# A change to a kernel

A Trainium2 kernel in raw Bass. Each change is traced through the code before it is run; then its result is given, and at the end why.

## The inputs

From the reference program:

~~~python
D_MODEL = 2048
BATCH = 1
SEQ = 512
DEPTH = 1
DEC_BATCH = 8
DEC_SEQ = 8
PAST_LEN = 4096
PAGE_SIZE = 128
A_HEAD = 64
A_WIDTH = D_MODEL // 2
A_HEADS = A_WIDTH // A_HEAD
A_DECAY_LORA = 64
A_ICL_LORA = 64
A_GATE_LORA = 160
A_GN_EPS = 64e-5
B_HEADS = 8
B_QK_HEAD = (D_MODEL // 2) // B_HEADS
B_V_HEAD = 2 * B_QK_HEAD
B_QK_WIDTH = B_HEADS * B_QK_HEAD
B_V_WIDTH = B_HEADS * B_V_HEAD
RET_CHUNK = 128
ROT_BASE = 10000.0
N_KEYS = 128
N_EXPERTS = N_KEYS * N_KEYS
PEER_HEADS = 8
PEER_QDIM = 256
PEER_TOPK = 16
PEER_BLOCK = 128
NORM_EPS = 1e-6
SHIFT_W = 3 * A_WIDTH + A_DECAY_LORA + A_ICL_LORA + A_GATE_LORA
A_SPLITS = [A_WIDTH, 2 * A_WIDTH, 3 * A_WIDTH, 3 * A_WIDTH + A_DECAY_LORA,
            3 * A_WIDTH + A_DECAY_LORA + A_ICL_LORA]
IN_SPLITS = [SHIFT_W, SHIFT_W + B_QK_WIDTH, SHIFT_W + 2 * B_QK_WIDTH,
             SHIFT_W + 2 * B_QK_WIDTH + B_V_WIDTH, SHIFT_W + 2 * B_QK_WIDTH + 2 * B_V_WIDTH]
IN_W = IN_SPLITS[-1] + 2 * D_MODEL
def setup_inputs(seed: int = 0) -> dict:
    key = jax.random.key(seed)
    ks = jax.random.split(key, 32)
    def nrm(k, shape, scale):
        return jax.random.normal(k, shape, F32) * scale
    L = DEPTH
    return {
        'x_prompt': nrm(ks[0], (BATCH, SEQ, D_MODEL), 1.0),
        'x_sample': nrm(ks[1], (DEC_BATCH, DEC_SEQ, D_MODEL), 1.0),
        'state_shift': nrm(ks[2], (L, DEC_BATCH, SHIFT_W), 1.0),
        'state_wkv': nrm(ks[3], (L, DEC_BATCH, A_HEADS, A_HEAD, A_HEAD), 0.3),
        'state_ret': nrm(ks[4], (L, DEC_BATCH, B_HEADS, B_QK_HEAD, B_V_HEAD), 0.3),
        'norm1': 1.0 + nrm(ks[5], (L, D_MODEL), 0.02),
        'w_in': nrm(ks[6], (L, D_MODEL, IN_W), D_MODEL ** -0.5),
        'mu_shift': jax.random.uniform(ks[7], (L, SHIFT_W), F32),
        'w0': jax.random.uniform(ks[8], (L, A_WIDTH), F32, -4.0, 1.0),
        'w_w2': nrm(ks[9], (L, A_DECAY_LORA, A_WIDTH), 0.1 * A_DECAY_LORA ** -0.5),
        'a0': nrm(ks[10], (L, A_WIDTH), 0.1),
        'w_a2': nrm(ks[11], (L, A_ICL_LORA, A_WIDTH), 0.1 * A_ICL_LORA ** -0.5),
        'w_g2': nrm(ks[12], (L, A_GATE_LORA, A_WIDTH), A_GATE_LORA ** -0.5),
        'k_k': 0.85 + nrm(ks[13], (L, A_WIDTH), 0.05),
        'k_a': 1.0 + nrm(ks[14], (L, A_WIDTH), 0.05),
        'r_k': nrm(ks[15], (L, A_WIDTH), 0.1),
        'lnx_w': 1.0 + nrm(ks[16], (L, A_WIDTH), 0.02),
        'lnx_b': nrm(ks[17], (L, A_WIDTH), 0.02),
        'w_pa': nrm(ks[18], (L, A_WIDTH, D_MODEL), A_WIDTH ** -0.5),
        'w_pb': nrm(ks[19], (L, B_V_WIDTH, D_MODEL), B_V_WIDTH ** -0.5),
        'w_out': nrm(ks[20], (L, D_MODEL, D_MODEL), D_MODEL ** -0.5),
        'norm2': 1.0 + nrm(ks[21], (L, D_MODEL), 0.02),
        'peer_wq': nrm(ks[22], (L, D_MODEL, PEER_HEADS * PEER_QDIM), D_MODEL ** -0.5),
        'peer_keys': nrm(ks[23], (L, PEER_HEADS, 2, N_KEYS, PEER_QDIM // 2), (PEER_QDIM // 2) ** -0.5),
        'peer_u': nrm(ks[24], (L, N_EXPERTS, D_MODEL), D_MODEL ** -0.5),
        'peer_v': nrm(ks[25], (L, N_EXPERTS, D_MODEL), PEER_HEADS ** -0.5),
        'norm_f': 1.0 + nrm(ks[26], (D_MODEL,), 0.02),
    }
def setup_inputs(seed=0):
    import zlib
    import numpy as np
    out = dict(_drawn_inputs(seed))
    spreads = {}
    factors = {'w_w2': 6.602, 'lnx_w': 10.471, 'lnx_b': 10.995, 'norm_f': 24.264, 'norm2': 9.109}
    for name, (base, spread) in spreads.items():
        noise = np.random.default_rng([zlib.crc32(name.encode()), seed]).standard_normal(out[name].shape)
        drawn = base * np.exp(spread * noise) if base else spread * noise
        out[name] = jnp.asarray(drawn.astype(out[name].dtype))
    for name, factor in factors.items():
        out[name] = (out[name] * factor).astype(out[name].dtype)
    return out
~~~

## The kernel

This version passes the check below. Parts that the changes do not touch are left out, as marked.

~~~python
from contextlib import ExitStack
import numpy as np
# ... lines 3 to 8 stand in the diff
AX = mybir.AxisListType
P = 128
D = 2048
DC = D // P
TP = 512
NSEQ, LSEQ = 8, 8
TS = NSEQ * LSEQ
T = TP + TS
HT = T // 2
HEAD = 64
PAIRS = 8
C = 64
NCH = T // C
GRP = 3
PAST = 4096
PH = 8
NK = 128
# ... lines 26 to 32 stand in the diff
NRC = TP // RC
VH = 256
ROWS = 128
RET_CON = T + RC + TS + 3 + NSEQ
DECAY = float(np.exp(-0.5))
EPS = 1e-6
GN_EPS = 64e-5
class Steps:
    def __init__(self, sem, names):
        self.sem, self.names, self.n = sem, {x: k + 1 for k, x in enumerate(names)}, len(names)
        self.told = 0
    def ahead(self, eng):
        eng.sem_inc(self.sem, self.n)
    def of(self, i, name, back=0):
        return (i + (1 - back)) * self.n + self.names[name]
    def last(self, i, names):
        return (i + 1) * self.n + max(self.names[x] for x in names)
    def step(self, name):
        assert self.names[name] == self.told % self.n + 1, (name, self.told)
        self.told += 1
        return self.sem
def halves(ap):
    return ap.rearrange("p (a b) -> p a b", a=2)
def project(pe, out, weight, act, k=DC):
    for c in range(k):
        for h in range(2):
# ... lines 59 to 65 stand in the diff
        ss = ctx.enter_context(nc.semaphore(tag + "_summed"))
        ms = ctx.enter_context(nc.semaphore(tag + "_mean"))
# ... lines 68 to 73 stand in the diff
        @block.sync
        def _(sp):
            if load is not None:
                for q in range(4):
                    sp.dma_start(src[:, 4 * q:4 * q + 4, :], load[:, 4 * q:4 * q + 4, :]).then_inc(ld, 16)
            if store is not None:
                for q in range(4):
                    sp.wait_ge(dn, 4 * q + 4)
                    sp.dma_start(store[:, 4 * q:4 * q + 4, :], dst[:, 4 * q:4 * q + 4, :]).then_inc(st, 16)
                sp.wait_ge(st, 64)
        @block.scalar
        def _(act):
            for c in range(DC):
                if load is not None:
                    act.wait_ge(ld, 64)
                act.activation(dst[:, c, :], src[:, c, :], ACT.Square).then_inc(sq, 1)
            act.wait_ge(ms, 1)
# ... lines 91 to 96 stand in the diff
                pe.wait_ge(sq, c + 1)
                for h in range(2):
                    last = pe.matmul(pz[:, h, :], K.ones[:, :], dst[:, c, h * HT:(h + 1) * HT],
                                     start=(c == 0), stop=(c == DC - 1))
            last.then_inc(ss, 1)
        @block.vector
        def _(dve):
            dve.wait_ge(ss, 1)
            dve.tensor_scalar(halves(rstd[:, :]), pz, 1.0 / D, EPS, ALU.mult, ALU.add).then_inc(ms, 1)
            dve.wait_ge(rs, 1)
# ... lines 107 to 112 stand in the diff
        ("F2", "f", "F", "B", None, None),
        ("f4", "B", "A", "E", None, None),
        ("F4", "A", "B", "H", "J", None),
        ("D1", "G", "IF", "L", None, None),
        ("f8", "H", "E", None, "A", None),
        ("D2", "J", "A", "B", None, None),
# ... lines 119 to 124 left out
        ("Z", "J", "B", "Z", None, None),
    ]
def rwkv_stage(nc, K, a):
    with ExitStack() as ctx:
        def sb(name, shape):
            return ctx.enter_context(nc.sbuf_tensor("rwkv_" + name, shape, F32))
        def sem(name):
            return ctx.enter_context(nc.semaphore("rwkv_" + name))
# ... lines 133 to 137 left out
        s0 = sb("s0", [P, NSEQ, HEAD])
# ... lines 139 to 151 left out
        rs, ks, vs = sb("rs", [P, T]), sb("ks", [P, T]), sb("vs", [P, T])
# ... lines 153 to 159 left out
        low = sb("low", [P, NCH, P])
# ... lines 161 to 179 left out
        pe_s = Steps(sem("tensor"), ["r", "k", "v", "w", "a", "g", "ss", "bon"]
                     + [f"{x}{c}" for c in range(NCH) for x in "xt"] + inv + chain
                     + ["sR", "s8", "sY", "sU", "sV", "sS", "yT"])
        v_s = Steps(sem("vector"), ["sh_r", "sh_k", "ksq", "sh_v", "cse", "max", "rp", "b", "pq"]
# ... lines 184 to 188 left out
        a_s = Steps(sem("scalar"), ["ev_r", "ev_k", "ev_v", "sg", "at", "gg", "rkk", "exp"]
# ... lines 190 to 192 left out
        p_s = Steps(sem("pool"), ["in_r", "in_k", "out_r", "in_v", "out_k", "out_v", "bp", "kp", "vp"])
        consts = sem("consts")
        lw = sem("lora_weights")
        wt = [sem("tile_" + x) for x in "rkv"]
        small = sem("small_weights")
        stored = sem("stored")
# ... lines 199 to 206 left out
        Z = [K.ps[:, 0:2, 0:HT], K.ps[:, 2:4, 0:HT]]
        X = [K.ps[:, 4 + b, :] for b in range(4)]
# ... lines 209 to 211 left out
        def evacuate(act, z, src, n=P):
# ... lines 213 to 237 left out
        def _(sp):
            sp.dma_start(lora_w, a["w_lora"]).then_inc(lw, 16)
            for dst, src in ((par, "w_par"), (lmu, "lora_mu"), (shin, "shift_in"), (one0, "c_one0"),
                             (mask, "c_mask"), (moff, "c_moff"), (mlow, "c_mlow"), (mseq, "c_mseq"),
                             (blk, "c_blk"), (sel, "c_sel")):
                sp.dma_start(dst[:], a[src]).then_inc(consts, 16)
            sp.wait_ge(lz, 3)
            with sp.Fori(0, PAIRS) as i:
                for t, x in enumerate("rkv"):
                    sp.wait_ge(pe_s.sem, pe_s.of(i, x, 1))
                    sp.dma_start(ring[:, t, :, :], a["w_rkv"][i, t]).then_inc(wt[t], 16)
# ... lines 249 to 252 left out
                sp.dma_start(s0[:, :, :], a["wkv_in"][i]).then_inc(small, 16)
        @block.gpsimd
        def _(pool):
# ... lines 256 to 275 left out
            with pool.Fori(0, PAIRS) as i:
# ... lines 277 to 311 left out
                pad("v", vs, None).then_inc(p_s.step("vp"), 1)
                pool.drain()
        @block.scalar
        def _(act):
            a_s.ahead(act)
            act.sem_inc(stored, 48)
            for t, n in ((0, P), (1, P), (2, 32)):
# ... lines 319 to 323 left out
                evacuate(act, zx[:, t % 2, :], Z[t % 2], n).then_inc(lev, 1)
# ... lines 325 to 328 left out
            with act.Fori(0, PAIRS) as i:
                for x, z, slot in (("r", 0, 0), ("k", 1, 1), ("v", 0, 0)):
# ... lines 331 to 338 left out
                    evacuate(act, zx[:, slot, :], Z[z]).then_inc(a_s.step("ev_" + x), 1)
                act.wait_ge(pe_s.sem, pe_s.of(i, "w"))
                act.wait_ge(v_s.sem, v_s.of(i, "oa", 1))
                act.activation(halves(sg[:, :]), Z[1], ACT.Sigmoid, bias=par[:, i, 3:4]).then_inc(a_s.step("sg"), 1)
                act.wait_ge(pe_s.sem, pe_s.of(i, "a"))
                act.activation(halves(at[:, :]), Z[0], ACT.Sigmoid, bias=par[:, i, 4:5]).then_inc(a_s.step("at"), 1)
                act.wait_ge(pe_s.sem, pe_s.of(i, "g"))
                act.copy(halves(gg[:, :]), Z[1]).then_inc(a_s.step("gg"), 1)
# ... lines 347 to 354 left out
                for c in range(NCH):
                    act.wait_ge(v_s.sem, v_s.of(i, f"mt{c}"))
                    act.copy(tok[:, c, :], X[2 + c % 2][:, P:P + 320]).then_inc(a_s.step(f"tv{c}"), 1)
                for g, cc in enumerate(groups):
                    for n, (name, _, _, to, _, _) in enumerate(plan):
                        if to:
                            act.wait_ge(pe_s.sem, pe_s.of(i, f"{g}_{name}"))
                            dst = zz[:, cc[0]:cc[-1] + 1, :] if to == "Z" else mats[to][:, :, :]
                            src = X[(g * len(plan) + n) % 4][:, 0:GRP * P].rearrange("p (a b) -> p a b", a=GRP)
                            act.copy(dst, src).then_inc(a_s.step(f"{g}_{name}"), 1)
                for c in range(NCH - 1):
                    act.wait_ge(pe_s.sem, pe_s.of(i, f"Y{c}"))
                    act.copy(yy[:, c, :], X[2][:, 0:HEAD]).then_inc(a_s.step(f"Y{c}"), 1)
# ... lines 368 to 372 left out
                act.dma_start(K.oa[i], oo[:, :]).then_inc(stored, 16)
                act.dma_start(a["wkv_out"][i, :, 0, :], st[:, 0, :]).then_inc(stored, 16)
                act.dma_start(a["wkv_out"][i, :, 1:1 + NSEQ, :], so[:, :, :]).then_inc(stored, 16)
# ... lines 376 to 378 left out
            act.wait_ge(stored, 48 * PAIRS + 48)
        @block.tensor
        def _(pe):
# ... lines 382 to 394 left out
            with pe.Fori(0, PAIRS) as i:
                for t, (x, z) in enumerate((("r", 0), ("k", 1), ("v", 0))):
                    pe.wait_ge(wt[t], 16 * i + 16)
# ... lines 398 to 516 left out
        def _(dve):
# ... lines 518 to 525 left out
            with dve.Fori(0, PAIRS) as i:
# ... lines 527 to 571 left out
                for c in range(NCH):
                    kind = c // (NCH - 1)
# ... lines 574 to 584 left out
                for g, cc in enumerate(groups):
# ... lines 586 to 589 left out
                    for n, (name, _, _, to, plus, minus) in enumerate(plan):
                        if plus or minus:
                            src = X[(g * len(plan) + n) % 4][:, 0:GRP * P].rearrange("p (a b) -> p a b", a=GRP)
                            if to:
                                src = mats[to][:, :, :]
# ... lines 595 to 677 left out
def ret_stage(nc, K, a):
    with ExitStack() as ctx:
        def sb(name, shape):
            return ctx.enter_context(nc.sbuf_tensor("ret_" + name, shape, F32))
        def sem(name):
            return ctx.enter_context(nc.semaphore("ret_" + name))
# ... lines 684 to 695 left out
        ot, o2, gate, ob = (sb(x, [P, 2, T]) for x in ("ot", "o2", "gate", "ob"))
# ... lines 697 to 699 left out
        kdec, gc, gs, kdecs = con[:, o:o + 1], con[:, o + 1:o + 2], con[:, o + 2:o + 3], con[0:TS, o + 3:o + 3 + NSEQ]
        NT = NRC + 1
        pe_s = Steps(sem("tensor"), ["q", "k"] + [f"v{c}" for c in range(NT)] + ["swq", "swk", "g0", "g1"]
                     + [f"s{c}" for c in range(NT)] + [x for c in range(NRC) for x in (f"o{c}", f"R{c}")]
                     + [f"o{NRC}"] + [f"RS{p}" for p in range(4)] + ["ss"])
        v_s = Steps(sem("vector"), ["q", "k"] + [f"s{c}" for c in range(NT)] + [f"R{c}" for c in range(NRC)]
                    + [f"RS{p}" for p in range(4)] + ["ms", "ob"])
        a_s = Steps(sem("scalar"), ["q", "k"] + [f"v{c}" for c in range(NT)] + ["g0", "g1"]
                    + [f"o{c}" for c in range(NT)] + ["sq", "rstd"])
        wts = [sem("w_" + x) for x in ("q", "k", "g0", "g1")]
        wvs, cons, consts, r0s, stored = sem("w_v"), sem("head_consts"), sem("consts"), sem("state_in"), sem("stored")
        Z = [K.ps[:, 0:2, 0:HT], K.ps[:, 2:4, 0:HT]]
        X = [K.ps[:, 4 + b, :] for b in range(4)]
# ... lines 713 to 716 left out
        def _(sp):
            for dst, src in ((cos, "c_cos"), (sin, "c_sin"), (perm, "c_perm")):
                sp.dma_start(dst[:, :], a[src]).then_inc(consts, 16)
# ... lines 720 to 730 left out
        def _(pe):
            pe_s.ahead(pe)
            pe.wait_ge(consts, 48)
            with pe.Fori(0, HB) as i:
                def matrix(x, z):
                    t = ("q", "k", "g0", "g1").index(x)
                    pe.wait_ge(wts[t], 16 * i + 16)
                    project(pe, Z[z], w4[:, t, :, :], K.hn).then_inc(pe_s.step(x), 1)
# ... lines 739 to 766 left out
                for c in range(NRC):
                    pe.wait_ge(v_s.sem, v_s.of(i, f"R{c - 1}" if c else f"s{NRC}"))
# ... lines 769 to 775 left out
                    pe.matmul(X[1][:, 0:VH], kd[:, c, :], vt[:, c, :], start=True, stop=True)\
                        .then_inc(pe_s.step(f"R{c}"), 1)
# ... lines 778 to 787 left out
                for p in range(4):
                    pe.wait_ge(v_s.sem, v_s.of(i, f"R{NRC - 1}" if p < 3 else "RS0"))
# ... lines 790 to 800 left out
        def _(act):
            a_s.ahead(act)
            act.sem_inc(stored, 48)
            with act.Fori(0, HB) as i:
                act.wait_ge(pe_s.sem, pe_s.of(i, "q"))
                act.copy(halves(qr[:, :]), Z[0]).then_inc(a_s.step("q"), 1)
                act.wait_ge(pe_s.sem, pe_s.of(i, "k"))
                act.activation(halves(kr[:, :]), Z[1], ACT.Copy, scale=float(P) ** -0.5).then_inc(a_s.step("k"), 1)
                for c in range(NT):
                    n = RC if c < NRC else TS
                    act.wait_ge(pe_s.sem, pe_s.of(i, f"v{c}"))
                    act.copy(vt[0:n, c, :], X[c % 2][0:n, 0:VH]).then_inc(a_s.step(f"v{c}"), 1)
                for h in range(2):
# ... lines 814 to 816 left out
                    act.activation(halves(gate[:, h, :]), Z[h], ACT.Silu).then_inc(a_s.step(f"g{h}"), 1)
# ... lines 818 to 829 left out
                act.dma_start(K.ob[i], ob[:, :, :]).then_inc(stored, 16)
                act.dma_start(a["ret_out"][i, :, 0, :], rst[:, NRC % 2, :]).then_inc(stored, 16)
                act.dma_start(a["ret_out"][i, :, 1:1 + NSEQ, :], rout[:, :, :]).then_inc(stored, 16)
            act.wait_ge(stored, 48 * HB + 48)
        @block.vector
        def _(dve):
            v_s.ahead(dve)
            dve.wait_ge(consts, 48)
            with dve.Fori(0, HB) as i:
# ... lines 839 to 861 left out
                dve.wait_ge(stored, 48 * i + 48)
                for c in range(NRC):
                    dve.wait_ge(pe_s.sem, pe_s.of(i, f"R{c}"))
# ... lines 865 to 869 left out
                    last.then_inc(v_s.step(f"R{c}"), 1)
# ... lines 871 to 885 left out
def merge_stage(nc, K, a, m):
    with ExitStack() as ctx:
        def sb(name, shape):
            return ctx.enter_context(nc.sbuf_tensor("mrg_" + name, shape, F32))
        def sem(name):
            return ctx.enter_context(nc.semaphore("mrg_" + name))
        oa, ob = sb("oa", [P, PAIRS, T]), sb("ob", [P, HB * 2, T])
        KT = {"ga": DC, "gb": DC, "pa": PAIRS, "pb": 2 * HB}
# ... lines 894 to 897 left out
        pe_s = Steps(sem("tensor"), list(KT))
        v_s = Steps(sem("vector"), ["a", "m"])
        a_s = Steps(sem("scalar"), ["ga", "gb"])
        wt = {x: sem("w_" + x) for x in KT}
        loaded = sem("loaded")
        block = ctx.enter_context(nc.Block())
        @block.sync
        def _(sp):
            with sp.Fori(0, DC) as i:
                for x in KT:
                    sp.wait_ge(pe_s.sem, pe_s.of(i, x, 1))
                    sp.dma_start(w[x][:, :, :], a["w_" + x][i]).then_inc(wt[x], 16)
        @block.gpsimd
        def _(pool):
            pool.dma_start(oa[:, :, :], K.oa.rearrange("i p t -> p i t")).then_inc(loaded, 16)
            pool.dma_start(ob[:, :, :].rearrange("p (i h) t -> p i h t", h=2),
                           K.ob.rearrange("i p h t -> p i h t")).then_inc(loaded, 16)
        @block.tensor
        def _(pe):
            pe_s.ahead(pe)
            with pe.Fori(0, DC) as i:
                for x in KT:
                    pe.wait_ge(wt[x], 16 * i + 16)
                    if x in ("ga", "gb"):
                        pe.wait_ge(a_s.sem, a_s.of(i, x, 1))
                    else:
                        pe.wait_ge(loaded, 32)
                        pe.wait_ge(v_s.sem, v_s.of(i, "a" if x == "pa" else "m", 1))
                    project(pe, banks[x], w[x], acts[x], KT[x]).then_inc(pe_s.step(x), 1)
        @block.scalar
        def _(act):
            a_s.ahead(act)
            with act.Fori(0, DC) as i:
                for x, s in (("ga", sa), ("gb", s2)):
                    act.wait_ge(pe_s.sem, pe_s.of(i, x))
                    act.wait_ge(v_s.sem, v_s.of(i, "m", 1))
                    act.activation(halves(s[:, :]), banks[x], ACT.Sigmoid).then_inc(a_s.step(x), 1)
# ... lines 935 to 947 left out
def out_stage(nc, K, a, m, x1):
    with ExitStack() as ctx:
        def sem(name):
            return ctx.enter_context(nc.semaphore("out_" + name))
        w = ctx.enter_context(nc.sbuf_tensor("out_w", [P, 2, DC, P], F32))
        pe_s, v_s = Steps(sem("tensor"), ["0", "1"]), Steps(sem("vector"), ["0", "1"])
        wt, loaded = [sem("w0"), sem("w1")], sem("loaded")
        block = ctx.enter_context(nc.Block())
        @block.sync
        def _(sp):
            with sp.Fori(0, DC // 2) as i:
                for u in range(2):
                    sp.wait_ge(pe_s.sem, pe_s.of(i, str(u), 1))
                    sp.dma_start(w[:, u, :, :], a["w_out"][2 * i + u]).then_inc(wt[u], 16)
        @block.scalar
        def _(act):
            act.dma_start(x1[:, :, :], a["x"]).then_inc(loaded, 16)
        @block.tensor
        def _(pe):
            pe_s.ahead(pe)
            with pe.Fori(0, DC // 2) as i:
                for u in range(2):
                    pe.wait_ge(wt[u], 16 * i + 16)
                    pe.wait_ge(v_s.sem, v_s.of(i, str(u), 1))
                    project(pe, K.ps[:, 2 * u:2 * u + 2, 0:HT], w[:, u, :, :], m).then_inc(pe_s.step(str(u)), 1)
        @block.vector
        def _(dve):
            v_s.ahead(dve)
            dve.wait_ge(loaded, 16)
            with dve.Fori(0, DC // 2) as i:
                for u in range(2):
                    dve.wait_ge(pe_s.sem, pe_s.of(i, str(u)))
                    x = halves(x1[:, 2 * i + u, :])
                    dve.tensor_tensor(x, x, K.ps[:, 2 * u:2 * u + 2, 0:HT], ALU.add).then_inc(v_s.step(str(u)), 1)
def route_stage(nc, K, a, top_v, top_i):
    with ExitStack() as ctx:
        def sb(name, shape, dt=F32):
# ... lines 985 to 1008 stand in the diff
        @block.tensor
        def _(pe):
            pe_s.ahead(pe)
# ... lines 1012 to 1020 stand in the diff
                        m = P if n < NTT - 1 else TS
                        last = pe.matmul(K.ps[0:m, 4 + 2 * u + n // 4, NK * (n % 4):NK * (n % 4) + NK],
                                         qt[:, u, P * n:P * n + m], keys[:, 2 * i + u, :], start=True, stop=True)
                    last.then_inc(pe_s.step(f"s{u}"), 1)
        @block.scalar
        def _(act):
            a_s.ahead(act)
# ... lines 1028 to 1033 stand in the diff
                    act.wait_ge(pe_s.sem, pe_s.of(i, f"s{u}"))
                    act.wait_ge(v_s.sem, v_s.of(i, str(u), 1))
                    act.copy(sc[:, u, 0:4, :], K.ps[:, 4 + 2 * u, :].rearrange("p (n k) -> p n k", n=4))
                    act.copy(sc[0:TS, u, 4, :], K.ps[0:TS, 5 + 2 * u, 0:NK]).then_inc(a_s.step(f"s{u}"), 1)
        @block.vector
# ... lines 1039 to 1044 stand in the diff
                    for n in range(NTT):
                        dve.max(val[:, n, 0:8], sc[:, u, n, :])
                    dve.drain()
                    for n in range(NTT):
                        dve.max_index(idx[:, n, 0:8], val[:, n, 0:8], sc[:, u, n, :])
                        dve.match_replace(s2[:, n, :], val[:, n, 0:8], sc[:, u, n, :], LEAST)
                    dve.drain()
                    for n in range(NTT):
                        dve.max(val[:, n, 8:16], s2[:, n, :])
                    dve.drain()
                    for n in range(NTT):
                        dve.max_index(idx[:, n, 8:16], val[:, n, 8:16], s2[:, n, :])
                    dve.drain()
                    dve.tensor_copy(top_v[:, :, 2 * i + u, :], val[:, :, :])
                    dve.tensor_copy(top_i[:, :, 2 * i + u, :], idx[:, :, :]).then_inc(v_s.step(str(u)), 1)
                    dve.drain()
def pick_stage(nc, K, a, top_v, top_i, slots):
    with ExitStack() as ctx:
        def sb(name, shape, dt=F32):
            return ctx.enter_context(nc.sbuf_tensor("pk_" + name, shape, dt))
        def sem(name):
            return ctx.enter_context(nc.semaphore("pk_" + name))
        cand, cand2, eq = (sb(x, [P, PH, TOPK * TOPK]) for x in ("cand", "cand2", "eq"))
        flat, pos = sb("flat", [P, PH, TOPK], U32), sb("pos", [P, 2, PH, TOPK], U32)
        posf, best = sb("posf", [P, 2, PH, TOPK]), sb("best", [P, PH, TOPK])
        ids = sb("ids", [P, 3, PH, TOPK])
        total = sb("total", [P, PH])
        iota = sb("iota", [P, TOPK])
        pe_s, a_s = Steps(sem("tensor"), ["t"]), Steps(sem("scalar"), ["e", "t"])
        v_s = Steps(sem("vector"), ["d", "ids"])
        loaded = sem("iota_in")
        block = ctx.enter_context(nc.Block())
        @block.sync
        def _(sp):
            sp.dma_start(iota[:, :], a["c_iota"][:, 0:TOPK]).then_inc(loaded, 16)
        @block.vector
        def _(dve):
            v_s.ahead(dve)
            dve.wait_ge(loaded, 16)
            with dve.Fori(0, NTT) as i:
# ... lines 1085 to 1101 left out
                gate = ids[:, 2, :, :]
# ... lines 1103 to 1130 left out
        def _(act):
            a_s.ahead(act)
            with act.Fori(0, NTT) as i:
# ... lines 1134 to 1136 left out
                act.copy(slots[:, :, bass.ds(P * i, P)], K.ps[:, 0, 0:3 * P].rearrange("p (s t) -> p s t", s=3))\
                    .then_inc(a_s.step("t"), 1)
        @block.tensor
        def _(pe):
            pe_s.ahead(pe)
            with pe.Fori(0, NTT) as i:
                pe.wait_ge(v_s.sem, v_s.of(i, "ids"))
                pe.wait_ge(a_s.sem, a_s.of(i, "t", 1))
                for s in range(3):
                    last = pe.transpose(K.ps[:, 0, P * s:P * s + P], ids[:, s, :, :].rearrange("p h k -> p (h k)"),
                                        K.ident[:, :])
                last.then_inc(pe_s.step("t"), 1)
def gates_stage(nc, K, a, slots):
    with ExitStack() as ctx:
        def sb(name, shape):
            return ctx.enter_context(nc.sbuf_tensor("gt_" + name, shape, F32))
        def sem(name):
            return ctx.enter_context(nc.semaphore("gt_" + name))
        iota = sb("iota", [P, P])
        rows, cols = sb("rows", [P, 16, P]), sb("cols", [P, 16, P])
        stage = sb("stage", [P, 2, ROWS, TC])
        Q = ["0", "1", "2", "3"]
        pe_s, a_s = Steps(sem("tensor"), Q), Steps(sem("scalar"), Q)
        v_s = Steps(sem("vector"), Q)
        loaded, stored = sem("iota_in"), [sem("stored0"), sem("stored1")]
        PER = TC // 16
        NST = T // TC // 2
        block = ctx.enter_context(nc.Block())
        @block.sync
        def _(sp):
            sp.dma_start(iota[:, :], a["c_iota"]).then_inc(loaded, 16)
            for b in range(2):
                sp.sem_inc(stored[b], 16)
# ... lines 1170 to 1177 stand in the diff
            with eng.Fori(0, NST) as s:
                for b in range(2):
                    with eng.Fori(0, PER) as q:
                        body((2 * s + b) * PER + q, s, b, q)
        @block.vector
        def _(dve):
            v_s.ahead(dve)
            dve.wait_ge(loaded, 16)
            def body(i, s, b, q):
                for g in range(4):
                    dve.wait_ge(pe_s.sem, pe_s.of(i, Q[g], 1))
                    for t in range(4 * g, 4 * g + 4):
                        at = bass.ds(16 * i + t, 1)
                        dve.tensor_scalar(cols[:, t, :], iota[:, :], slots[:, 1, at], None, ALU.is_equal)
                        last = dve.tensor_scalar(rows[:, t, :], iota[:, :], slots[:, 0, at], slots[:, 2, at],
                                                 ALU.is_equal, ALU.mult)
                    last.then_inc(v_s.step(Q[g]), 1)
            turns(dve, body)
        @block.tensor
        def _(pe):
            pe_s.ahead(pe)
            def body(i, s, b, q):
                for g in range(4):
                    pe.wait_ge(v_s.sem, v_s.of(i, Q[g]))
                    pe.wait_ge(a_s.sem, a_s.of(i, Q[g], 1))
                    for t in range(4):
                        last = pe.matmul(K.ps[:, g, P * t:P * t + P], cols[:, 4 * g + t, :], rows[:, 4 * g + t, :],
                                         start=True, stop=True)
                    last.then_inc(pe_s.step(Q[g]), 1)
            turns(pe, body)
        @block.scalar
        def _(act):
            a_s.ahead(act)
            def body(i, s, b, q):
                act.wait_ge(stored[b], 16 * s + 16)
                for g in range(4):
                    act.wait_ge(pe_s.sem, pe_s.of(i, Q[g]))
                    act.copy(stage[:, b, :, bass.ds(16 * q + 4 * g, 4)].rearrange("p i t -> p t i"),
# ... lines 1216 to 1291 stand in the diff
    t = np.arange(C)
    h2, t2 = np.repeat([0, 1], C), np.tile(t, 2)
    same = h2[:, None] == h2[None, :]
    i, s = t2[:, None], t2[None, :]
    out = {}
    mask = np.zeros((P, 2, 4, P))
# ... lines 1298 to 1323 left out
    for h in range(HB):
# ... lines 1325 to 1328 left out
        ds = ts[None, :] - ts[:, None]
# ... lines 1330 to 1346 left out
def lay_out(i):
# ... lines 1348 to 1375 left out
    q0, k0, v0, g0, m0 = 3360, 3360 + 1024, 3360 + 2048, 3360 + 4096, 3360 + 6144
    gate = columns(w[:, g0:m0]).reshape(HB, 2, P, DC, P)
# ... lines 1378 to 1384 left out
    out["w_q"] = columns(A["peer_wq"][0])
    out["keys"] = np.ascontiguousarray(A["peer_keys"][0].transpose(3, 0, 1, 2).reshape(P, 2 * PH, NK))
    out["peer_u"] = np.ascontiguousarray(A["peer_u"][0].reshape(ROWS, P, DC, P).transpose(0, 3, 2, 1))
    out["peer_v"] = np.ascontiguousarray(A["peer_v"][0].reshape(ROWS, P, DC, P))
    return out
OUTS = {"y": (P, DC, T), "ret_out": (HB, P, 1 + NSEQ, VH), "shift_out": (P, 3 * PAIRS + 3, 1 + NSEQ), "wkv_out": (PAIRS, P, 1 + NSEQ, HEAD)}
def build(nc, a):
    K = Kit()
    with ExitStack() as ctx:
        K.ps = ctx.enter_context(nc.psum_tensor("ps", [P, 8, 512], F32))
        K.ones = ctx.enter_context(nc.sbuf_tensor("ones", [P, P], F32))
        K.ident = ctx.enter_context(nc.sbuf_tensor("ident", [P, P], F32))
        K.half30 = ctx.enter_context(nc.sbuf_tensor("half30", [P, 1], F32))
        K.hn = ctx.enter_context(nc.sbuf_tensor("hn", [P, DC, T], F32))
        K.oa = nc.dram_tensor("oa", (PAIRS, P, T), F32, kind="Internal").ap()
        K.ob = nc.dram_tensor("ob", (HB, P, 2, T), F32, kind="Internal").ap()
        g1 = ctx.enter_context(nc.sbuf_tensor("g1", [P, DC], F32))
        s_c = ctx.enter_context(nc.semaphore("constants"))
        s_1 = ctx.enter_context(nc.semaphore("ones_made"))
        with nc.Block() as block:
            @block.sync
            def _(sp):
                for dst, src in ((K.ident, "c_ident"), (K.half30, "c_half30"), (g1, "g_norm1")):
                    sp.dma_start(dst[:, :], a[src]).then_inc(s_c, 16)
                sp.wait_ge(s_c, 48)
            @block.gpsimd
            def _(pool):
                pool.memset(K.ones[:, :], 1.0).then_inc(s_1, 1)
                pool.wait_ge(s_1, 1)
        with nc.sbuf_tensor("x1a", [P, DC, T], F32) as xt:
# ... lines 1415 to 1421 stand in the diff
            out_stage(nc, K, a, m, x1)
        s_g = ctx.enter_context(nc.semaphore("gains"))
        with nc.Block() as block:
            @block.sync
            def _(sp):
# ... lines 1427 to 1442 stand in the diff
    nc = bacc.Bacc("TRN2", target_bir_lowering=False, num_devices=1)
    arrays = lay_out(inputs)
    a = {n: nc.dram_tensor(n, v.shape, F32, kind="ExternalInput").ap() for n, v in arrays.items()}
    a.update({n: nc.dram_tensor(n, s, F32, kind="ExternalOutput").ap() for n, s in OUTS.items()})
    build(nc, a)
# ... lines 1448 to 1458 left out
~~~

## The check

Each version is built for the chip and then run in the instruction-level simulator with its race detector on. The run must end, and the outputs must be finite and agree with the reference within bounds. A version can fail by a data race, a semaphore race, a deadlock, NaN or inf, wrong values, a read of memory that it has not written, or a refusal by the build. The simulator fills memory that was never written with NaN and refuses most reads of bytes that still belong to an earlier tile. The race detector takes semaphore waits and drains, with what follows from them, as order. Queue order serves between TensorE's matmuls and transposes, except in the row-tile case below; on another engine it does not order a compute instruction's write after an earlier compute instruction's read, whatever the distance. It also counts as data races, when nothing orders them, two engines on one PSUM bank and 32-partition quadrant, reads included; two matmuls from different row tiles of one tiling mode into one bank and quadrant; and two Pool instructions in which different Q7 cores both read or both write the same 16 partitions, the cores being counted from each operand's start partition. A wait on an engine's compute instruction covers its earlier compute instructions. Most reads of SBUF or PSUM bytes last written under another tensor's name are refused, padding included.

## Change 1, to the kernel above

~~~diff
--- before.py
+++ after.py
@@ -3,6 +3,7 @@
 import concourse.bass as bass
 from concourse import mybir
 F32 = mybir.dt.float32
+F32R = mybir.dt.float32r
 U32 = mybir.dt.uint32
 ALU = mybir.AluOpType
 ACT = mybir.ActivationFunctionType
@@ -26,7 +27,7 @@
 TOPK = 16
 NTT = -(-T // P)
 LEAST = -3.0e38
-TC = 96
+TC = 48
 LORA = 288
 HB = 8
 RC = 128
@@ -59,7 +60,17 @@
             last = pe.matmul(out[:, h, :], weight[:, c, :], act[:, c, h * HT:(h + 1) * HT],
                              start=(c == 0), stop=(c == k - 1))
     return last
-def norm_stage(nc, K, tag, src, dst, gain, load=None, store=None):
+def project3(pe, out, wh, wl, ah, al, k=DC):
+    for c in range(k):
+        for h in range(2):
+            t = slice(h * HT, (h + 1) * HT)
+            pe.matmul(out[:, h, :], wh[:, c, :], ah[:, c, t], start=(c == 0), stop=False)
+            pe.matmul(out[:, h, :], wh[:, c, :], al[:, c, t], start=False, stop=False)
+        for h in range(2):
+            t = slice(h * HT, (h + 1) * HT)
+            last = pe.matmul(out[:, h, :], wl[:, c, :], ah[:, c, t], start=False, stop=(c == k - 1))
+    return last
+def norm_stage(nc, K, tag, src, dst, gain, load=None, store=None, parts=None):
     with ExitStack() as ctx:
         ld = ctx.enter_context(nc.semaphore(tag + "_loaded"))
         sq = ctx.enter_context(nc.semaphore(tag + "_squared"))
@@ -68,6 +79,7 @@
         rs = ctx.enter_context(nc.semaphore(tag + "_rstd"))
         dn = ctx.enter_context(nc.semaphore(tag + "_normed"))
         st = ctx.enter_context(nc.semaphore(tag + "_stored"))
+        hi = ctx.enter_context(nc.semaphore(tag + "_high"))
         rstd = ctx.enter_context(nc.sbuf_tensor(tag + "_r", [P, T], F32))
         pz = K.ps[:, 0:2, 0:HT]
         block = ctx.enter_context(nc.Block())
@@ -91,6 +103,9 @@
             act.activation(rstd[:, :], rstd[:, :], ACT.Ln)
             act.drain()
             act.activation(rstd[:, :], rstd[:, :], ACT.Exp, scale=-0.5).then_inc(rs, 1)
+            for c in range(DC if parts else 0):
+                act.wait_ge(dn, c + 1)
+                act.copy(parts[0][:, c, :], dst[:, c, :]).then_inc(hi, 1)
         @block.tensor
         def _(pe):
             for c in range(DC):
@@ -107,6 +122,9 @@
             for c in range(DC):
                 dve.scalar_tensor_tensor(out=dst[:, c, :], in0=src[:, c, :], scalar=gain[:, c:c + 1],
                                          in1=rstd[:, :], op0=ALU.mult, op1=ALU.mult).then_inc(dn, 1)
+            for c in range(DC if parts else 0):
+                dve.wait_ge(hi, c + 1)
+                dve.tensor_tensor(parts[1][:, c, :], dst[:, c, :], parts[0][:, c, :].bitcast(F32), ALU.subtract)
 def inverse_plan():
     return [
         ("f2", "F", "f", "A", "G", None),
@@ -985,24 +1003,25 @@
             return ctx.enter_context(nc.sbuf_tensor("rt_" + name, shape, dt))
         def sem(name):
             return ctx.enter_context(nc.semaphore("rt_" + name))
-        w = sb("w", [P, 2, DC, P])
+        w = sb("w", [P, DC, P])
+        wh, wl = sb("wh", [P, 2, DC, P], F32R), sb("wl", [P, 2, DC, P], F32R)
         keys = sb("keys", [P, 2 * PH, NK])
         qt = sb("qt", [P, 2, T])
         sc = sb("sc", [P, 2, NTT, NK])
         s2 = sb("s2", [P, NTT, NK])
         val, idx = sb("val", [P, NTT, TOPK]), sb("idx", [P, NTT, TOPK], U32)
         pe_s = Steps(sem("tensor"), ["q0", "q1", "s0", "s1"])
-        a_s = Steps(sem("scalar"), ["q0", "q1", "s0", "s1"])
-        v_s = Steps(sem("vector"), ["met0", "0", "met1", "1"])
-        wt, loaded, zeroed = [sem("w0"), sem("w1")], sem("keys_in"), sem("zeroed")
+        a_s = Steps(sem("scalar"), ["w0", "w1", "q0", "q1", "s0", "s1"])
+        v_s = Steps(sem("vector"), ["w0", "w1", "met0", "0", "met1", "1"])
+        wt, loaded, zeroed = sem("w"), sem("keys_in"), sem("zeroed")
         block = ctx.enter_context(nc.Block())
         @block.sync
         def _(sp):
             sp.dma_start(keys[:, :, :], a["keys"]).then_inc(loaded, 16)
             with sp.Fori(0, PH) as i:
                 for u in range(2):
-                    sp.wait_ge(pe_s.sem, pe_s.of(i, f"q{u}", 1))
-                    sp.dma_start(w[:, u, :, :], a["w_q"][2 * i + u]).then_inc(wt[u], 16)
+                    sp.wait_ge(v_s.sem, v_s.of(i, "w1", 1) if u == 0 else v_s.of(i, "w0"))
+                    sp.dma_start(w[:, :, :], a["w_q"][2 * i + u]).then_inc(wt, 16)
         @block.gpsimd
         def _(pool):
             pool.memset(sc[:, :, NTT - 1, :], 0.0).then_inc(zeroed, 1)
@@ -1012,9 +1031,9 @@
             pe.wait_ge(loaded, 16)
             with pe.Fori(0, PH) as i:
                 for u in range(2):
-                    pe.wait_ge(wt[u], 16 * i + 16)
+                    pe.wait_ge(v_s.sem, v_s.of(i, f"w{u}"))
                     pe.wait_ge(a_s.sem, a_s.of(i, f"q{u}", 1))
-                    project(pe, K.ps[:, 2 * u:2 * u + 2, 0:HT], w[:, u, :, :], K.hn).then_inc(pe_s.step(f"q{u}"), 1)
+                    project3(pe, K.ps[:, 2 * u:2 * u + 2, 0:HT], wh[:, u, :, :], wl[:, u, :, :], K.hh, K.hl).then_inc(pe_s.step(f"q{u}"), 1)
                 for u in range(2):
                     pe.wait_ge(a_s.sem, a_s.last(i, [f"q{u}"]) if u else a_s.of(i, "q1"))
                     for n in range(NTT):
@@ -1028,6 +1047,10 @@
             act.wait_ge(zeroed, 1)
             with act.Fori(0, PH) as i:
                 for u in range(2):
+                    act.wait_ge(wt, 32 * i + 16 * u + 16)
+                    act.wait_ge(pe_s.sem, pe_s.of(i, f"q{u}", 1))
+                    act.copy(wh[:, u, :, :], w[:, :, :]).then_inc(a_s.step(f"w{u}"), 1)
+                for u in range(2):
                     act.wait_ge(pe_s.sem, pe_s.of(i, f"q{u}"))
                     act.copy(halves(qt[:, u, :]), K.ps[:, 2 * u:2 * u + 2, 0:HT]).then_inc(a_s.step(f"q{u}"), 1)
                 for u in range(2):
@@ -1039,6 +1062,10 @@
         def _(dve):
             v_s.ahead(dve)
             with dve.Fori(0, PH) as i:
+                for u in range(2):
+                    dve.wait_ge(a_s.sem, a_s.of(i, f"w{u}"))
+                    dve.tensor_tensor(wl[:, u, :, :], w[:, :, :], wh[:, u, :, :].bitcast(F32), ALU.subtract)\
+                        .then_inc(v_s.step(f"w{u}"), 1)
                 for u in range(2):
                     dve.wait_ge(a_s.sem, a_s.of(i, f"s{u}"))
                     dve.sem_inc(v_s.step(f"met{u}"), 1)
@@ -1170,8 +1197,7 @@
             with sp.Fori(0, NST) as s:
                 for b in range(2):
                     sp.wait_ge(a_s.sem, a_s.of((2 * s + b) * PER + PER - 1, "3"))
-                    sp.dma_start(K.gates[:, :, bass.ds(TC * (2 * s + b), TC)].rearrange("i j t -> j i t"),
-                                 stage[:, b, :, :]).then_inc(stored[b], 16)
+                    sp.dma_start(K.gates[:, 2 * s + b, :, :], stage[:, b, :, :]).then_inc(stored[b], 16)
             for b in range(2):
                 sp.wait_ge(stored[b], 16 * NST + 16)
         def turns(eng, body):
@@ -1216,76 +1242,131 @@
                              K.ps[:, g, :].rearrange("p (t i) -> p t i", t=4)).then_inc(a_s.step(Q[g]), 1)
             turns(act, body)
 def experts_stage(nc, K, a, x1):
-    R = 4
+    R = 2
     with ExitStack() as ctx:
-        def sb(name, shape):
-            return ctx.enter_context(nc.sbuf_tensor("ex_" + name, shape, F32))
+        def sb(name, shape, dt=F32):
+            return ctx.enter_context(nc.sbuf_tensor("ex_" + name, shape, dt))
         def sem(name):
             return ctx.enter_context(nc.semaphore("ex_" + name))
-        u, v = sb("u", [P, R, DC, P]), sb("v", [P, R, DC, P])
-        g, h = sb("g", [P, R, T]), sb("h", [P, R, T])
-        U, V = [f"u{r}" for r in range(R)], [f"v{d}" for d in range(DC)]
-        pe_s = Steps(sem("tensor"), U + V)
-        v_s = Steps(sem("vector"), U + V)
-        a_s = Steps(sem("scalar"), U)
-        us, vs = [sem(f"u{r}_in") for r in range(R)], [sem(f"v{r}_in") for r in range(R)]
-        gs = [sem(f"gates{r}_in") for r in range(R)]
+        u, uh, ul = sb("u", [P, DC, P]), sb("uh", [P, R, DC, P], F32R), sb("ul", [P, R, DC, P], F32R)
+        v, vh, vl = sb("v", [P, DC, P]), sb("vh", [P, R, DC, P], F32R), sb("vl", [P, R, DC, P], F32R)
+        g, h = sb("g", [P, T]), sb("h", [P, T])
+        hh, hl = sb("hh", [P, R, T], F32R), sb("hl", [P, R, T], F32R)
+        V = [f"V{d}" for d in range(DC)]
+        pe_s = Steps(sem("tensor"), ["U0", "U1"] + V)
+        a_s = Steps(sem("scalar"), ["u1", "v0", "gelu0", "h0", "v1", "gelu1", "h1", "u0"])
+        v_s = Steps(sem("vector"), ["u1", "v0", "gate0", "h0", "v1", "gate1", "h1"] + V[:9] + ["u0"] + V[9:])
+        us, vs, gs = sem("u_in"), sem("v_in"), sem("gates_in")
         Z = [K.ps[:, 2 * n:2 * n + 2, 0:HT] for n in range(4)]
+        N = ROWS // R
         block = ctx.enter_context(nc.Block())
+        def by_stage(g):
+            return g[:, :].rearrange("p (s t) -> p s t", t=TC)
+        def every_turn(eng, body):
+            with eng.Fori(0, N - 1) as i:
+                body(i, False)
+            body(N - 1, True)
         @block.sync
         def _(sp):
-            with sp.Fori(0, ROWS // R) as i:
-                for r in range(R):
-                    sp.wait_ge(pe_s.sem, pe_s.of(i, U[r], 1))
-                    sp.dma_start(u[:, r, :, :], a["peer_u"][R * i + r]).then_inc(us[r], 16)
-                    sp.wait_ge(v_s.sem, v_s.of(i, U[r], 1))
-                    sp.dma_start(g[:, r, :], K.gates[R * i + r]).then_inc(gs[r], 16)
-                sp.wait_ge(pe_s.sem, pe_s.of(i, V[-1], 1))
-                for r in range(R):
-                    sp.dma_start(v[:, r, :, :], a["peer_v"][R * i + r]).then_inc(vs[r], 16)
+            sp.dma_start(u[:, :, :], a["peer_u"][0]).then_inc(us, 16)
+            def body(i, last):
+                sp.wait_ge(v_s.sem, v_s.of(i, "u0", 1))
+                sp.dma_start(u[:, :, :], a["peer_u"][R * i + 1]).then_inc(us, 16)
+                sp.wait_ge(v_s.sem, v_s.of(i, "v1", 1))
+                sp.dma_start(v[:, :, :], a["peer_v"][R * i]).then_inc(vs, 16)
+                sp.wait_ge(v_s.sem, v_s.of(i, "gate1", 1))
+                sp.dma_start(by_stage(g), K.gates[:, :, R * i, :]).then_inc(gs, 16)
+                if not last:
+                    sp.wait_ge(v_s.sem, v_s.of(i, "u1"))
+                    sp.dma_start(u[:, :, :], a["peer_u"][R * i + 2]).then_inc(us, 16)
+                sp.wait_ge(v_s.sem, v_s.of(i, "v0"))
+                sp.dma_start(v[:, :, :], a["peer_v"][R * i + 1]).then_inc(vs, 16)
+                sp.wait_ge(v_s.sem, v_s.of(i, "gate0"))
+                sp.dma_start(by_stage(g), K.gates[:, :, R * i + 1, :]).then_inc(gs, 16)
+            every_turn(sp, body)
         @block.tensor
         def _(pe):
             pe_s.ahead(pe)
-            with pe.Fori(0, ROWS // R) as i:
+            def body(i, last):
                 for r in range(R):
-                    pe.wait_ge(us[r], 16 * i + 16)
-                    if r >= 2:
-                        pe.wait_ge(a_s.sem, a_s.of(i, U[r - 2]))
-                    else:
-                        pe.wait_ge(a_s.sem, a_s.of(i, U[r + 2], 1))
-                    project(pe, Z[r % 2], u[:, r, :, :], K.hn).then_inc(pe_s.step(U[r]), 1)
+                    pe.wait_ge(v_s.sem, v_s.of(i, "u0", 1) if r == 0 else v_s.of(i, "u1"))
+                    pe.wait_ge(a_s.sem, a_s.of(i, f"gelu{r}", 1))
+                    project3(pe, Z[r], uh[:, r, :, :], ul[:, r, :, :], K.hh, K.hl).then_inc(pe_s.step(f"U{r}"), 1)
                 for d in range(DC):
-                    if d == 0:
-                        for r in range(R):
-                            pe.wait_ge(vs[r], 16 * i + 16)
-                    if d >= 2:
-                        pe.wait_ge(v_s.sem, v_s.of(i, V[d - 2]))
+                    pe.wait_ge(v_s.sem, v_s.of(i, V[d - 2]) if d >= 2 else v_s.of(i, "v1"))
+                    z = Z[2 + d % 2]
                     for r in range(R):
-                        if d == 0:
-                            pe.wait_ge(v_s.sem, v_s.of(i, U[r]))
+                        if d == 0 and r == 1:
+                            pe.wait_ge(v_s.sem, v_s.of(i, "h1"))
                         for n in range(2):
-                            last = pe.matmul(Z[2 + d % 2][:, n, :], v[:, r, d, :], h[:, r, n * HT:(n + 1) * HT],
-                                             start=(r == 0), stop=(r == R - 1))
-                    last.then_inc(pe_s.step(V[d]), 1)
+                            t = slice(n * HT, (n + 1) * HT)
+                            pe.matmul(z[:, n, :], vh[:, r, d, :], hh[:, r, t], start=(r == 0), stop=False)
+                            pe.matmul(z[:, n, :], vh[:, r, d, :], hl[:, r, t], start=False, stop=False)
+                        for n in range(2):
+                            t = slice(n * HT, (n + 1) * HT)
+                            done = pe.matmul(z[:, n, :], vl[:, r, d, :], hh[:, r, t], start=False, stop=(r == R - 1))
+                    done.then_inc(pe_s.step(V[d]), 1)
+            every_turn(pe, body)
         @block.scalar
         def _(act):
             a_s.ahead(act)
-            with act.Fori(0, ROWS // R) as i:
-                for r in range(R):
-                    act.wait_ge(pe_s.sem, pe_s.of(i, U[r]))
-                    act.activation(halves(h[:, r, :]), Z[r % 2], ACT.Gelu).then_inc(a_s.step(U[r]), 1)
+            act.wait_ge(us, 16)
+            act.copy(uh[:, 0, :, :], u[:, :, :]).then_inc(us, 1)
+            def body(i, last):
+                def row(r):
+                    act.wait_ge(pe_s.sem, pe_s.of(i, f"U{r}"))
+                    act.wait_ge(v_s.sem, v_s.of(i, "h1", 1) if r == 0 else v_s.of(i, "h0"))
+                    act.activation(halves(h[:, :]), Z[r], ACT.Gelu).then_inc(a_s.step(f"gelu{r}"), 1)
+                    act.wait_ge(v_s.sem, v_s.of(i, f"gate{r}"))
+                    act.copy(hh[:, r, :], h[:, :]).then_inc(a_s.step(f"h{r}"), 1)
+                act.wait_ge(pe_s.sem, pe_s.of(i, V[-1], 1))
+                act.wait_ge(us, 32 * i + 33)
+                act.copy(uh[:, 1, :, :], u[:, :, :]).then_inc(a_s.step("u1"), 1)
+                act.wait_ge(vs, 32 * i + 16)
+                act.copy(vh[:, 0, :, :], v[:, :, :]).then_inc(a_s.step("v0"), 1)
+                row(0)
+                act.wait_ge(vs, 32 * i + 32)
+                act.copy(vh[:, 1, :, :], v[:, :, :]).then_inc(a_s.step("v1"), 1)
+                row(1)
+                if not last:
+                    act.wait_ge(us, 32 * i + 49)
+                    act.copy(uh[:, 0, :, :], u[:, :, :]).then_inc(a_s.step("u0"), 1)
+            every_turn(act, body)
         @block.vector
         def _(dve):
+            dve.wait_ge(us, 17)
+            dve.tensor_tensor(ul[:, 0, :, :], u[:, :, :], uh[:, 0, :, :].bitcast(F32), ALU.subtract)
+            dve.drain()
             v_s.ahead(dve)
-            with dve.Fori(0, ROWS // R) as i:
-                for r in range(R):
-                    dve.wait_ge(a_s.sem, a_s.of(i, U[r]))
-                    dve.wait_ge(gs[r], 16 * i + 16)
-                    dve.tensor_tensor(h[:, r, :], h[:, r, :], g[:, r, :], ALU.mult).then_inc(v_s.step(U[r]), 1)
+            def body(i, last):
+                def low(name, out, src, high):
+                    dve.wait_ge(a_s.sem, a_s.of(i, name))
+                    dve.tensor_tensor(out, src[:], high.bitcast(F32), ALU.subtract).then_inc(v_s.step(name), 1)
+                def row(r):
+                    dve.wait_ge(a_s.sem, a_s.of(i, f"gelu{r}"))
+                    dve.wait_ge(gs, 32 * i + 16 * r + 16)
+                    dve.tensor_tensor(h[:, :], h[:, :], g[:, :], ALU.mult).then_inc(v_s.step(f"gate{r}"), 1)
+                    low(f"h{r}", hl[:, r, :], h, hh[:, r, :])
+                low("u1", ul[:, 1, :, :], u, uh[:, 1, :, :])
+                low("v0", vl[:, 0, :, :], v, vh[:, 0, :, :])
+                row(0)
+                low("v1", vl[:, 1, :, :], v, vh[:, 1, :, :])
+                row(1)
                 for d in range(DC):
+                    if d in (3, 5, 7, 9) and not last:
+                        q = slice(2 * (d - 3), 2 * (d - 3) + 4)
+                        if d == 3:
+                            dve.wait_ge(a_s.sem, a_s.of(i, "u0"))
+                        low_u = dve.tensor_tensor(ul[:, 0, q, :], u[:, q, :], uh[:, 0, q, :].bitcast(F32), ALU.subtract)
+                    if d == 9:
+                        if last:
+                            dve.sem_inc(v_s.step("u0"), 1)
+                        else:
+                            low_u.then_inc(v_s.step("u0"), 1)
                     x = halves(x1[:, d, :])
                     dve.wait_ge(pe_s.sem, pe_s.of(i, V[d]))
                     dve.tensor_tensor(x, x, Z[2 + d % 2], ALU.add).then_inc(v_s.step(V[d]), 1)
+            every_turn(dve, body)
 class Kit:
     pass
 def constants():
@@ -1415,7 +1496,7 @@
             norm_stage(nc, K, "n1", xt, K.hn, g1, load=a["x"])
         rwkv_stage(nc, K, a)
         ret_stage(nc, K, a)
-        x1 = ctx.enter_context(nc.sbuf_tensor("x1", [P, DC, T], F32))
+        x1 = K.hn
         g2 = ctx.enter_context(nc.sbuf_tensor("g2", [P, 2, DC], F32))
         with nc.sbuf_tensor("m", [P, DC, T], F32) as m:
             merge_stage(nc, K, a, m)
@@ -1427,16 +1508,20 @@
                 for n, src in enumerate(("g_norm2", "g_normf")):
                     sp.dma_start(g2[:, n, :], a[src]).then_inc(s_g, 16)
                 sp.wait_ge(s_g, 32)
-        norm_stage(nc, K, "n2", x1, K.hn, g2[:, 0, :])
-        K.gates = nc.dram_tensor("gates", (ROWS, P, T), F32, kind="Internal").ap()
-        with nc.sbuf_tensor("slots", [P, 3, NTT * P], F32) as slots:
-            with (nc.sbuf_tensor("top_v", [P, NTT, 2 * PH, TOPK], F32) as top_v,
-                  nc.sbuf_tensor("top_i", [P, NTT, 2 * PH, TOPK], F32) as top_i):
-                route_stage(nc, K, a, top_v, top_i)
-                pick_stage(nc, K, a, top_v, top_i, slots)
-            gates_stage(nc, K, a, slots)
-        experts_stage(nc, K, a, x1)
-        norm_stage(nc, K, "nf", x1, K.hn, g2[:, 1, :], store=a["y"])
+        K.gates = nc.dram_tensor("gates", (P, T // TC, ROWS, TC), F32, kind="Internal").ap()
+        with (nc.sbuf_tensor("hn_high", [P, DC, T], F32R) as K.hh,
+              nc.sbuf_tensor("hn_low", [P, DC, T], F32R) as K.hl):
+            with nc.sbuf_tensor("hn2", [P, DC, T], F32) as hn2:
+                norm_stage(nc, K, "n2", x1, hn2, g2[:, 0, :], parts=(K.hh, K.hl))
+            with nc.sbuf_tensor("slots", [P, 3, NTT * P], F32) as slots:
+                with (nc.sbuf_tensor("top_v", [P, NTT, 2 * PH, TOPK], F32) as top_v,
+                      nc.sbuf_tensor("top_i", [P, NTT, 2 * PH, TOPK], F32) as top_i):
+                    route_stage(nc, K, a, top_v, top_i)
+                    pick_stage(nc, K, a, top_v, top_i, slots)
+                gates_stage(nc, K, a, slots)
+            experts_stage(nc, K, a, x1)
+        with nc.sbuf_tensor("y_sb", [P, DC, T], F32) as y:
+            norm_stage(nc, K, "nf", x1, y, g2[:, 1, :], store=a["y"])
 def kernel(**inputs):
     import concourse.bacc as bacc
     from concourse.bass_utils import run_bass_kernel_spmd
~~~

### Trace

1. Hunks, in order.
- `F32R` defined. `TC` goes 96 to 48.
- `project3` added: three matmuls per chunk and half.
- `norm_stage` gains `parts`, semaphore `hi`, ScalarE copies and VectorE subtractions.
- `route_stage`: one `w`, new `wh`/`wl`, steps `w0`,`w1` on `a_s`,`v_s`, one `wt`.
- Gate store goes to `K.gates[:, 2*s+b, :, :]`.
- `experts_stage` rewritten: R=2, high/low pairs, `us`,`vs`,`gs`, last turn peeled, banks 0-7.
- `x1 = K.hn`; new `K.hh`, `K.hl`, `hn2`, `y`; `K.gates` becomes (128, 12, 128, 48).

2. Space, bytes per partition. Resident: three [16,576] tensors, 110592, plus 512+512+4+64+128 = 1220. Route adds 7680+10240+8192+32768+8192+4608+5120+2560+640 = 80000, total 191812. Experts add 40960+40960+4608+9216 = 95744, total 207556. The Trainium skill, "SBUF — State Buffer", gives about 208 KiB usable, so a little over 5,200 remain. It fits.

3. Operands. Both operands of each new matmul are `F32R` in SBUF, output 288 fp32 columns in one bank. `F32R` tiles are written by ScalarE and VectorE only, never by DMA, so no casting DMA arises. Whether the builder takes an engine write of `F32R`, the Trainium skill does not say. `start` is set once per bank: halves `h` or `n` sit in different banks. hi·hi + hi·lo + lo·hi drops only lo·lo.

4. `x1 = K.hn`. `out_stage` overwrites it with `a["x"]` in its own block, after `merge_stage`; later readers of the normed data use `K.hh`/`K.hl`. In `n2`, the copy of chunk c waits `dn >= c+1`; the subtraction waits `hi >= c+1`, which also orders VectorE's read of `dst` after its own write. All 16 chunks of both parts are written under their names.

5. Route, `v_s.n = 6`. Trip 0: SP waits `v_s >= 2`, met by `ahead` (6). ScalarE waits `wt >= 16`, copies `wh[:,0]`; VectorE writes `wl[:,0]`, `v_s` = 7; SP's u=1 wait is `of(0,"w0")` = 7, so `w` is reloaded after both readers. Trip 7: `wt >= 240, 256`, sixteen DMAs. Is `wh[:,u]` overwritten under TensorE? `act.wait_ge(pe_s.sem, pe_s.of(i, f"q{u}", 1))` closes it, and VectorE inherits that through `a_s`.
The new `w1` instruction stands just ahead of `dve.sem_inc(v_s.step("met0"), 1)`. Can `met0` stand in for `w1`? It follows the wait on `a_s` `s0`, which follows TensorE `s0`, `q1`, and TensorE's own wait on `w1`. So `w1` has already counted.

6. Gates. PER = 3, NST = 6, 12·3·16 = 576 tokens. `stage[j,b,i,t]` lands in `K.gates[j, stage, i, t]`; `K.gates[:, :, row, :]` returns `[j, stage, t]` into `by_stage(g)`. Indices reach stage 11 and row 127.

7. Experts prologue, `v_s.n = 24`, `a_s.n = 8`, N = 64. `us`: DMA 16, ScalarE +1 = 17, VectorE waits 17, subtracts, runs `dve.drain()`, then `ahead` gives 24. SP's wait `of(0,"u0",1)` = 17 and TensorE's same wait are met only then. The drain makes this sequencer increment safe.

8. Counts. Trip 0: `us >= 33`, then 49; trip 62: 2017, 2033; trip 63: 2049 = 1 + 128·16. Each next `u` load waits on a VectorE step (`u1`, `u0`) that follows ScalarE's wait, so one DMA is in flight per semaphore. `vs` and `gs` are gated the same way by `v1`/`v0` and `gate1`/`gate0`. `peer_u[R*i+2]` peaks at 126. Step orders match the lists: `u0` is issued at d=9, between `V8` and `V9`.

9. Buffers, a middle trip.
- `uh[:,1]`, `vh`, `hh`: `act.wait_ge(pe_s.sem, pe_s.of(i, V[-1], 1))` puts the writes after TensorE's reads. VectorE waited on the same `V15` for `ul[:,1]`, `vl`, `hl`.
- `h`: `gelu0` waits `h1` of the trip before, `gelu1` waits `h0`; each follows ScalarE's copy.
- `uh[:,0]`: written after the wait on `U1`. `ul[:,0]`: slices 0:4, 4:8, 8:12, 12:16 at d = 3, 5, 7, 9, after the wait on `V2`; complete.
- `Z[r]` waits `gelu{r}` of the trip before. d = 0, 1 wait `v1`, which covers `h0`, `v0` and the earlier `V14`, `V15`; `h1` is awaited before r=1.
No cycle appears: SP's waits come in the order VectorE produces them.

10. Last trip, i = 63, d = 9. `low_u` is skipped and the code runs `dve.sem_inc(v_s.step("u0"), 1)`. Its neighbour just ahead is
`dve.tensor_tensor(x, x, Z[2 + d % 2], ALU.add).then_inc(v_s.step(V[8]), 1)`, reading `Z[2]`, banks 4 and 5. No drain and no wait lies between them. The Trainium skill, "PSUM — Partial Sum Buffer", warns that a sequencer instruction waits only for earlier instructions to be dispatched, so its increment can fire while they are in flight.
Values: base 64·24 = 1536; `V7` gives 1551, `V8` 1552, `u0` 1553. TensorE at d = 10 runs `pe.wait_ge(v_s.sem, v_s.of(i, V[8]))`, that is 1552. With `V7` counted, either the `V8` add or the `sem_inc` brings the count to 1552. Does another line order them? The wait on `pe_s` `V9` comes after the `sem_inc`; the wait on `pe_s` `V8` precedes the add and says nothing of its completion. Nothing closes it. In trips 0 to 62 the increment rides on `low_u`, an engine instruction in VectorE's FIFO queue, so only the peeled turn is exposed.
Consequence: TensorE may start d = 10 into `Z[2]` while VectorE still reads it. That bank conflict comes after the ambiguous wait.

11. Final norm. Each chunk of `y` is written by the `Square` pass before any read of it; the store waits on `dn`. Nothing further is open.

12. Weighing. Steps 2 to 9 and 11 close, with the builder's handling of `F32R` writes left unstated. Step 10 leaves one wait, `v_s >= 1552`, that two unordered increments can meet; the lack of order is in the code on every schedule. The PSUM conflict on banks 4 and 5 is downstream of that wait and ranks second. The forecast is a semaphore race in the last turn of `experts_stage`.

Verdict before the run: it fails with a semaphore race (chance of passing: 17 in 100).

### Result

The version failed with a semaphore race.

~~~text
SemaphoreRace: DVE (I-6395) increments semaphore 181:ex_vector from 1552 to 1553 and is not ordered after PE (I-6063)'s wait for it >= 1551, which can be met by DVE (I-6392) (incremented it to 1551) and also by this update: on hardware the wait may pass after either.
~~~

## Trying a fix

Step 10 found this increment. It is I-6395, 1552 to 1553; the step named the wait for 1552, while PE's I-6063 is `V7`'s 1551, at d = 9, met by I-6392. A repair must order `sem_inc` after the counted adds; a drain directly ahead does.

~~~diff
--- before.py
+++ after.py
@@ -1361,4 +1361,5 @@
                     if d == 9:
                         if last:
+                            dve.drain()
                             dve.sem_inc(v_s.step("u0"), 1)
                         else:
~~~

The drain places `sem_inc` after the `V7` and `V8` adds have counted, so it follows the increments behind both 1551 and 1552. No count or space changes. The drain waits on adds whose TensorE input is already awaited, so no cycle arises. The route's `met0` is ordered through TensorE's wait on `w1`. What remains is a fault hidden behind this one, such as wrong values from the `F32R` parts; that seems less likely than a pass. Chance of passing: 87 in 100.

The patched version passed the check.

The run confirms that ordering `sem_inc` behind the counted adds is enough, and no second fault showed; the patched version was not run on a chip. The patch cures the fault. It adds one drain of VectorE, in the last turn. The "must" of the try is too strict: ordering `sem_inc` after the two waits, for 1551 and 1552, would be safe as well. Moving `sem_inc` below the wait on `V9` instead would not serve, since that wait says nothing of the `V8` add's completion.

## Why change 1 failed

Where every step adds 1, as here, an increment that a wait did not count is safe only when ordered after the wait or after the increments it counted. The Trainium skill, "PSUM — Partial Sum Buffer", adds that a sequencer instruction waits for dispatch, not completion. Before the change every step here rode on an engine instruction. The page states that a bank collision raises an error and corrupts reads, so a chip is exposed; how often is not run.

The trace in hindsight. Step 10 decided it: right line, right rule, and its values 1536, 1551, 1552 and 1553 recount correctly. Step 12 is false in "leaves one wait, `v_s >= 1552`": two waits are open, at d = 9 and at d = 10. The one at d = 9 guards `Z[3]`, banks 6 and 7, not 4 and 5. The conflict that step 12 ranks second, on `Z[2]`, is gone from the patched version, since the drain puts `u0` after `V8`. The doubt of step 3 is settled for the build: engine writes of `F32R` were accepted, and the 207556 bytes of step 2 fit. Step 9 is false in "SP's waits come in the order VectorE produces them": SP waits for the previous trip's `u0` (step 17) before its `v1` (5) and `gate1` (6). Its conclusion of no cycle still holds, since those two counts are already reached when `u0` has counted. Step 10 rested on no left-out lines.

To carry over. Where a bare `sem_inc` advances a semaphore that engine instructions also advance, as in this peeled last turn, list every earlier increment of that engine not yet known complete. Where each of these increments adds 1, as here, each wait on one of those values can be met early unless a drain or a chain of waits orders the `sem_inc` after the increments that the wait counts, or after the wait itself.
